# Two-layer transformer trunk with three gated attention branches and gated MLP

A Trainium2 kernel in Tile, and a series of changes to it. Each change is traced through the code, then its result is given.

The kernel runs two layers over 512 tokens of width 1024: a norm, projections for three attention branches C, A and B, sigmoid gates, branch projections, an output projection and an MLP with a short convolution. Each operand of the weight matmuls is split into a high and a low F32R part, and three products are summed in PSUM. A Python scheduler advances generator threads (`dense` for the weight blocks, and preparation, score, transpose and value threads for attention) and emits instructions in the order of an estimated clock. Most large tiles come from `slots`, a FIFO of 32 single-buffer [128, 1024] tags, and the threads wait on `flags` and on `slots.room` or `slots.free` before they take more. Branch B's raw and `V` tiles are parked in DRAM after its projections and reloaded once A is prepared; the framework adds the semaphores from the traced reads and writes.

## The inputs

The reference program's inputs, by name, type and shape:

~~~text
x: float32 [1, 512, 1024]
attn_norm: float32 [2, 1024]
w_in: float32 [2, 1024, 5376]
qn_a: float32 [2, 64]
kn_a: float32 [2, 64]
qn_b: float32 [2, 64]
kn_b: float32 [2, 64]
sinks: float32 [2, 8]
qn_c: float32 [2, 32]
kn_c: float32 [2, 32]
lam_q1: float32 [2, 32]
lam_k1: float32 [2, 32]
lam_q2: float32 [2, 32]
lam_k2: float32 [2, 32]
subln: float32 [2, 64]
w_pa: float32 [2, 256, 1024]
w_pb: float32 [2, 512, 1024]
w_pc: float32 [2, 256, 1024]
w_out: float32 [2, 1024, 1024]
mlp_norm: float32 [2, 1024]
w_up: float32 [2, 1024, 5632]
conv_w: float32 [2, 3, 5632]
conv_b: float32 [2, 5632]
w_down: float32 [2, 2816, 1024]
~~~

## The kernel

This version passes the check below. Parts that the changes do not touch are left out, as marked.

~~~python
import math
from collections import deque
from contextlib import ExitStack
import numpy as np
import concourse.bass as bass
import concourse.tile as tile
from concourse import mybir
from concourse._compat import with_exitstack
F32 = mybir.dt.float32
F32R = mybir.dt.float32r
AF = mybir.ActivationFunctionType
OP = mybir.AluOpType
L = 2
S = 512
D = 1024
TB = 4
DFF = 2816
NFC = DFF // 128
EPS = 1e-6
NEG = -1e30
NSLOT = 32
RAW_BUFS = 2
LOG = None
ORDER = ("QC", "QA", "QB", "gC0", "gC1", "pC0", "pC1", "gA0", "gA1", "pA0", "pA1", "gB0", "gB1", "pB0", "pB1")
CAP = 3.0
POOL_LEAD = 3.0
PRING = 2
UNPARK = 5
PTMAX = 4
QUOTA = 9
NTEMP = 5
COL = {"A": 0, "B": 768, "C": 1536}
GATE0 = {"A": 2304, "B": 3328, "C": 4352}
DH = {"A": 64, "B": 64, "C": 32}
NQ = {"A": 4, "B": 8, "C": 8}
NK = {"A": 4, "B": 2, "C": 8}
GOFF = {"A": 0, "B": 128, "C": 256}
WK = [256, 256, 384, 512]
PKL = 177
VEC = 456
def lam_init(l):
    return 0.8 - 0.6 * float(np.exp(-0.3 * l))
class Slots:
    def __init__(self, pool, n, est):
        self.pool = pool
        self.free = deque(range(n))
        self.of = {}
        self.count = 0
        self.low = n
        self.quota = 0
        self.held = 0
        self.mine = set()
        self.est = est
    def get(self, dtype=F32, held=False):
        i = self.free.popleft()
        self.low = min(self.low, len(self.free))
        self.count += 1
        t = self.pool.tile([128, 1024], dtype, tag=f"slot{i}", name=f"slot{i}_{self.count}")
        self.est.alloc(f"slot{i}", 1, t)
        self.of[id(t)] = (i, t)
        if held:
            self.held += 1
            self.mine.add(id(t))
        return t
    def put(self, *tiles):
        for t in tiles:
            i, _ = self.of.pop(id(t))
            self.free.append(i)
            if id(t) in self.mine:
                self.mine.discard(id(t))
                self.held -= 1
    def keep(self, *tiles):
        for t in tiles:
            self.mine.discard(id(t))
            self.held -= 1
    def settle(self):
        self.mine.clear()
        self.held = 0
        self.quota = 0
    def room(self, n):
        return len(self.free) - max(self.quota - self.held, 0) >= n
class Bufs:
    def __init__(self, pool, name, n, shape, est):
        self.pool, self.name, self.shape, self.est = pool, name, shape, est
        self.free = deque(range(n))
        self.of = {}
        self.last = {}
        self.count = 0
    def get(self, dtype=F32):
        i = self.free.popleft()
        self.count += 1
        nm = f"{self.name}{i}"
        t = self.est.alloc(nm, 1, self.pool.tile(self.shape, dtype, tag=nm, name=f"{nm}_{self.count}"))
        self.of[id(t)] = (i, t)
        self.last[i] = t.tensor.name
        return t
    def put(self, *tiles):
        for t in tiles:
            self.free.append(self.of.pop(id(t))[0])
    def any(self, n=1):
        return len(self.free) >= n
    def when(self, n=1):
        return max(self.est.used.get(self.last.get(i), 0.0) for i in list(self.free)[:n])
class Clocked:
    def __init__(self, est, eng, key):
        self._est, self._eng, self._key = est, eng, key
    def __getattr__(self, op):
        f = getattr(self._eng, op)
        est, key = self._est, self._key
        def run(*args, **kw):
            r = f(*args, **kw)
            est.note(key, op, args, kw)
            if LOG is not None:
                LOG[r.ins.name] = (key, est.last)
            return r
        return run
class Estimate:
    SEM = 0.16
    def __init__(self):
        self.clock = {"PE": 0.0, "ACT": 0.0, "DVE": 0.0, "POOL": 0.0, "SP": 0.0, "DMA": 0.0}
        self.table = None
        self.written = {}
        self.used = {}
        self.pred = {}
        self.rings = {}
    def alloc(self, tag, bufs, t):
        ring = self.rings.setdefault(tag, [])
        ring.append(t.tensor.name)
        if len(ring) > bufs:
            self.pred[t.tensor.name] = ring[-1 - bufs]
        return t
    def alloc_ready(self, tag, bufs, n=1):
        ring = self.rings.get(tag, [])
        i = len(ring) - bufs + n - 1
        return self.used.get(ring[i], 0.0) if i >= 0 else 0.0
    def ready(self, t):
        return self.written.get(t.tensor.name, 0.0) + self.SEM
    def cost(self, key, op, out, ins, kw, args):
# ... lines 139 to 147 left out
        if key == "ACT":
# ... lines 149 to 152 left out
            if op == "activation":
                f = args[2] if len(args) > 2 else kw.get("func")
                kind = {AF.Exp: "exp", AF.Sigmoid: "sig", AF.Silu: "silu", AF.Ln: "ln"}.get(f)
                if kind and kind != self.table:
                    self.table = kind
                    c += 1.28
            return c + (0.09 if "accum_out" in kw else 0.0)
# ... lines 160 to 204 left out
    def __init__(self, gen, prio):
        self.gen, self.prio = gen, prio
        self.cur = None
        self.live = True
        self.step()
    def step(self):
        try:
            self.cur = next(self.gen)
        except StopIteration:
            self.live = False
class Block:
    def __init__(self, tiles, nat, act, evac, n=512, pre=None, need=(), major=0, halves=False,
                 after=None, done=None, room=0):
        self.room = room
        self.tiles = tiles
        self.nat = nat
# ... lines 221 to 223 left out
        self.pre = pre
        self.need = need
        self.major = major
        self.halves = halves
        self.after = after
        self.done = done
@with_exitstack
def trunk(ctx: ExitStack, tc: tile.TileContext, out: bass.AP, a: dict):
    core = tc.nc
    est = Estimate()
    class nc:
        tensor = Clocked(est, core.tensor, "PE")
        vector = Clocked(est, core.vector, "DVE")
        scalar = Clocked(est, core.scalar, "ACT")
        gpsimd = Clocked(est, core.gpsimd, "POOL")
        sync = Clocked(est, core.sync, "SP")
    consts = ctx.enter_context(tc.tile_pool(name="consts", bufs=1))
    hpool = ctx.enter_context(tc.tile_pool(name="hpool", bufs=1))
    wpool = ctx.enter_context(tc.tile_pool(name="wpool", bufs=4))
    spool = ctx.enter_context(tc.tile_pool(name="spool", bufs=1))
    tpool = ctx.enter_context(tc.tile_pool(name="tpool", bufs=1))
    small = ctx.enter_context(tc.tile_pool(name="small", bufs=2))
    pd = ctx.enter_context(tc.tile_pool(name="pd", bufs=4, space=bass.MemoryType.PSUM))
    psc = ctx.enter_context(tc.tile_pool(name="psc", bufs=1, space=bass.MemoryType.PSUM))
    ptp = ctx.enter_context(tc.tile_pool(name="ptp", bufs=1, space=bass.MemoryType.PSUM))
    ctx.enter_context(tc.manual_schedule())
    slots = Slots(spool, NSLOT, est)
    spill = core.dram_tensor("x_spill", (TB, 128, D), F32, kind="Internal").ap()
    parked = core.dram_tensor("b_parked", (5, 128, D), F32, kind="Internal").ap()
    x_in = a["x"].rearrange("b (t p) d -> (b t) p d", p=128)
    o_out = out.rearrange("b (t p) d -> (b t) p d", p=128)
    temps = Bufs(tpool, "temp", NTEMP, [128, 512], est)
    tps = Bufs(ptp, "tp", 2, [128, 4, 128], est)
    sps = Bufs(psc, "s", 2, [128, 512], est)
    def dps():
        return est.alloc("d", 4, pd.tile([128, 512], F32, tag="d", name="d"))
    threads = []
    def spawn(gen, prio):
        t = Thread(gen, prio)
        if t.live:
            threads.append(t)
            threads.sort(key=lambda x: x.prio)
    def copy_any(o, i):
        if est.clock["ACT"] <= est.clock["DVE"] + 0.1:
            nc.scalar.copy(o, i)
        else:
            nc.vector.tensor_copy(o, i)
    def scale_any(o, i, sc):
        if est.clock["ACT"] + 0.2 <= est.clock["DVE"]:
            nc.scalar.activation(o, i, AF.Copy, scale=sc)
        else:
            nc.vector.tensor_scalar(o, i, sc, None, op0=OP.mult)
    def hl(hi, lo, src, acc=None):
        nc.scalar.copy(hi, src)
        nc.vector.tensor_sub(lo, src, hi.bitcast(F32))
    X = [None] * TB
    GB = {}
    def load_x(src, ts=range(TB)):
        for t in ts:
            X[t] = slots.get()
            nc.sync.dma_start(X[t], src[t])
    def load_gain(name, l):
        g = slots.get()
        GB[0] = g
        src = a[name]
        nc.sync.dma_start(g, bass.AP(tensor=src.tensor, offset=src.offset + l * D, ap=[[0, 128], [1, D]]))
    identf = consts.tile([128, 128], F32, name="identf")
    nc.scalar.dma_start(identf, a["c_ident"])
    mfull = consts.tile([128, 640], F32, name="mfull")
    mband = consts.tile([128, 256], F32, name="mband")
    onesf = temps.get()
    vecs = consts.tile([128, L, VEC], F32, name="vecs")
    sinks = vecs[:, :, 320:328]
    nsinks = consts.tile([128, L, 8], F32, name="nsinks")
    mhalf = consts.tile([128, 64], F32, name="mhalf")
    nc.vector.memset(mhalf, -0.5)
    pk = temps.get()
    def rest():
        src = a["vecs"]
        nc.sync.dma_start(vecs, bass.AP(tensor=src.tensor, offset=src.offset, ap=[[0, 128], [VEC, L], [1, VEC]]))
        nc.sync.dma_start(pk[:, :384].rearrange("p (j c) -> p j c", j=3), a["chans"].rearrange("(j p) c -> p j c", p=128))
        nc.sync.dma_start(mfull, a["c_mfull"])
        nc.sync.dma_start(mband, a["c_mband"])
        nc.sync.dma_start(onesf[:, :2], a["c_ones"])
    identr = consts.tile([128, 128], F32R, name="identr")
    nc.vector.tensor_copy(identr, identf)
    onesr = consts.tile([128, 2], F32R, name="onesr")
    lam = consts.tile([128, L], F32, name="lam")
    gsub = consts.tile([128, L], F32, name="gsub")
    packed = consts.tile([128, 384], F32, name="packed")
    def late_consts():
# ... lines 315 to 321 left out
        for l in range(L):
            v = small.tile([128, 2], F32, name="lamd", bufs=1)
            junk = small.tile([128, 32], F32, name="junk", bufs=1)
# ... lines 325 to 328 left out
            e = small.tile([128, 2], F32, name="lame", bufs=1)
            nc.scalar.activation(e, v, AF.Exp)
            nc.vector.tensor_sub(lam[:, l:l + 1], e[:, 0:1], e[:, 1:2])
            nc.vector.tensor_scalar(lam[:, l:l + 1], lam[:, l:l + 1], lam_init(l), None, op0=OP.add)
            nc.vector.tensor_scalar(gsub[:, l:l + 1], packed[:, l * PKL + 176:l * PKL + 177],
                                    1.0 - lam_init(l), None, op0=OP.mult)
        temps.put(onesf, pk)
    def rsqrt(v, n, tag):
        m = 1 if tag == "n" else 64
        r = small.tile([128, m], F32, name="rs" + tag, bufs=2 if tag == "n" else 1)[:, :n]
        nc.gpsimd.tensor_tensor(r, v, mhalf[:, :n], op=OP.pow)
        return r
    H = {}
    XN = {}
    def new_h():
        for i in range(2):
            for j in range(2):
                H[i, j] = hpool.tile([128, 4, 512], F32R, tag=f"h{i}{j}", name=f"h{i}{j}")
    def h_act(k, i):
        return H[i, k // 4][:, k % 4, :]
    def norm_a(t):
        sq = slots.get()
        ss = small.tile([128, 1], F32, name="nss")
        nc.scalar.activation(sq, X[t], AF.Square, accum_out=ss)
        nc.vector.tensor_scalar(ss, ss, 1.0 / D, EPS, op0=OP.mult, op1=OP.add)
        r = rsqrt(ss, 1, "n")
        nc.vector.scalar_tensor_tensor(sq, X[t], r, GB[0], op0=OP.mult, op1=OP.mult)
        XN[t] = sq
    def norm_b(t):
        for j in range(2):
            ps = tps.get()
            for c in range(4):
                nc.tensor.transpose(ps[:, c, :], XN[t][:, (4 * j + c) * 128:(4 * j + c + 1) * 128], identf)
            hi = H[0, j][:, :, t * 128:(t + 1) * 128]
            lo = H[1, j][:, :, t * 128:(t + 1) * 128]
            hl(hi, lo, ps)
            tps.put(ps)
        slots.put(XN.pop(t))
# ... lines 367 to 371 left out
    def cols(w, c0, n, nk):
        s = 1024 // n
        return [([w[:, k:k + s, c0:c0 + n]], list(range(k, k + s))) for k in range(0, nk, s)]
    def up_cols(w, f0):
        return [([w[:, k:k + 2, 0, f0:f0 + 256], w[:, k:k + 2, 1, f0:f0 + 256]], [k, k + 1])
                for k in range(0, 8, 2)]
    blocks = []
    wt = []
    W = {}
    RAW = {}
    state = {"dma": 0, "prep": 0, "fin": 0, "reserve": 0}
    early = {}
    wide = set()
    def ahead():
        return RAW_BUFS if state["prep"] or not wide else RAW_BUFS + len(wide)
    def w_dma(j):
        if early and j in early:
            early.pop(j)()
        src, ks, _ = wt[j]
        raw = slots.get() if j in wide else est.alloc("raw", RAW_BUFS, wpool.tile([128, 1024], F32, tag="raw", name="raw", bufs=RAW_BUFS))
        if len(src) == 1:
            nc.sync.dma_start(raw.rearrange("p (k c) -> p k c", k=len(ks)), src[0])
        else:
            v = raw.rearrange("p (k g c) -> p k g c", k=2, g=2)
            for g in range(2):
                nc.sync.dma_start(v[:, :, g, :], src[g])
        RAW[j] = raw
    def w_prep(j):
        hi = est.alloc("whi", 4, wpool.tile([128, 1024], F32R, tag="whi", name="whi"))
        lo = est.alloc("wlo", 4, wpool.tile([128, 1024], F32R, tag="wlo", name="wlo"))
        raw = RAW.pop(j)
        nc.scalar.copy(hi, raw)
        if threads[1:] and est.clock["POOL"] <= est.clock["PE"] + POOL_LEAD:
            nc.gpsimd.tensor_sub(lo, raw, hi.bitcast(F32))
        else:
            nc.vector.tensor_sub(lo, raw, hi.bitcast(F32))
        if j in wide:
            slots.put(raw)
        W[j] = (hi, lo)
    def pump(lead):
        while state["prep"] < min(state["fin"] + 4, lead, len(wt)):
            while state["dma"] < min(state["prep"] + ahead(), len(wt)):
                w_dma(state["dma"])
                state["dma"] += 1
            w_prep(state["prep"])
            state["prep"] += 1
        while state["dma"] < min(state["prep"] + ahead(), len(wt)):
            w_dma(state["dma"])
            state["dma"] += 1
    def add_block(b):
        b.t0 = len(wt)
        b.id = len(blocks)
        for src, ks in b.tiles:
            wt.append((src, ks, b))
        blocks.append(b)
        return b.id
    fin_blocks = set()
    flags = set()
    def mm6(b, ps, c, j, first, last, s0=0, s1=512):
        hi, lo = W[j]
        ks = wt[j][1]
        n = b.n
        for i, k in enumerate(ks):
            ah, al = b.act(k, 0), b.act(k, 1)
            if b.nat:
                wh, wl = hi[:, i * n:(i + 1) * n], lo[:, i * n:(i + 1) * n]
                sl = slice(c * 128, (c + 1) * 128)
                pr = ((ah[:, sl], wh), (ah[:, sl], wl), (al[:, sl], wh))
                o = ps[:, :n]
            else:
                sl = slice(i * n + c * 128, i * n + (c + 1) * 128)
# ... lines 443 to 445 left out
                o = ps[:, s0:s1]
            for q, (x, y) in enumerate(pr):
                nc.tensor.matmul(o, x, y, start=first and i == 0 and q == 0,
                                 stop=last and i == len(ks) - 1 and q == 2)
    def dense():
        for b in blocks:
            n = len(b.tiles)
            ps = [None] * 4
            def ok(b=b):
                return all(x in flags for x in b.need) and (not b.room or slots.room(b.room))
            def needs(i, c, b=b, ps=ps):
                r = [*W[b.t0 + i]]
                if b.need or i or c:
                    r.append(lambda: b.act(wt[b.t0 + i][1][-1], 1))
                if ps[c] is None:
                    r.append(("d", 4, 1))
                return r
            if b.halves or b.major == n:
                pump(b.t0 + n)
            else:
# ... lines 466 to 469 left out
            if b.halves:
                for h in range(2):
                    for c in range(4):
# ... lines 473 to 476 left out
                        for i in range(n):
                            mm6(b, ps[c], c, b.t0 + i, i == 0, i == n - 1, h * 256, h * 256 + 256)
                            if h == 1 and c == 3:
                                state["fin"] += 1
                                pump(b.t0 + n + 2)
                        if h == 1:
                            b.evac(c, ps[c])
                    if b.after:
                        b.after(h)
            else:
                groups = [[i] for i in range(n - b.major)]
                if b.major:
                    groups.append(list(range(n - b.major, n)))
                first = True
                for g in groups:
                    pump(b.t0 + g[-1] + (3 if len(g) == 1 else 1))
                    for c in range(4):
                        for i in g:
# ... lines 495 to 500 left out
                            if c == 3:
                                state["fin"] += 1
                                if len(g) > 1:
                                    pump(b.t0 + i + 3)
                        if g[-1] == n - 1:
                            b.evac(c, ps[c])
                            if b.after:
                                b.after(c)
            if b.done:
                b.done()
            fin_blocks.add(b.id)
    RW, SS, V, RS, NRS, RK, Y, SIG, M, MH = {}, {}, {}, {}, {}, {}, {}, {}, {}, {}
    def alloc_raw(br, l):
        RW[br] = [slots.get() for _ in range(2)]
        SS[br] = small.tile([128, TB, 16], F32, name="ss", bufs=2)
        RK[br] = small.tile([128, TB, NK[br]], F32, name="rk" + br, bufs=1)
        RS[br] = small.tile([128, TB, NQ[br]], F32, name="rq" + br, bufs=1)
        NRS[br] = small.tile([128, TB, NQ[br]], F32, name="nrq" + br, bufs=1)
    def raw_tb(br, t):
        return RW[br][t // 2][:, (t % 2) * 512:(t % 2) * 512 + 512]
    def sums(br, t, ps, n, g0, dh):
        sq = temps.get()
        nc.scalar.activation(sq[:, :n], ps, AF.Square)
        nc.vector.tensor_reduce(SS[br][:, t, g0:g0 + n // dh], sq[:, :n].rearrange("p (g d) -> p g d", d=dh),
                                axis=mybir.AxisListType.X, op=OP.add)
        temps.put(sq)
    def rstd_tb(br, t, g0, g1):
        nq = NQ[br]
        v = small.tile([128, 16], F32, name="vv")[:, :g1 - g0]
        nc.vector.tensor_scalar(v, SS[br][:, t, g0:g1], 1.0 / DH[br], EPS, op0=OP.mult, op1=OP.add)
        r = small.tile([128, 16], F32, name="rr")[:, :g1 - g0]
        nc.gpsimd.tensor_tensor(r, v, mhalf[:, :g1 - g0], op=OP.pow)
        sc = DH[br] ** -0.5
        if g0 < nq:
            nc.gpsimd.tensor_scalar(RS[br][:, t, :], r[:, :nq], sc, None, op0=OP.mult)
            nc.gpsimd.tensor_scalar(NRS[br][:, t, :], r[:, :nq], -sc, None, op0=OP.mult)
        if g1 > nq:
            nc.gpsimd.tensor_copy(RK[br][:, t, :], r[:, max(nq - g0, 0):])
    def evac_qk(br):
        def f(t, ps):
            nc.scalar.copy(raw_tb(br, t), ps)
            sums(br, t, ps, 512, 0, DH[br])
            rstd_tb(br, t, 0, 512 // DH[br])
        return f
    def alloc_v(br):
        V[br] = (slots.get(F32R), slots.get(F32R))
        if br == "B":
            RW["Bk"] = [slots.get()]
    def evac_v(br):
        def f(t, ps):
            hi, lo = [v[:, t * 256:(t + 1) * 256] for v in V[br]]
            if br == "B":
                nc.scalar.copy(RW["Bk"][0][:, t * 128:(t + 1) * 128], ps[:, :128])
                sums("B", t, ps[:, :128], 128, 8, 64)
                rstd_tb("B", t, 8, 10)
                src = ps[:, 128:256].rearrange("p (g d) -> p g d", d=64)[:, :, None, :].to_broadcast([128, 2, 2, 64])
                hi = hi.rearrange("p (g e d) -> p g e d", g=2, e=2)
                lo = lo.rearrange("p (g e d) -> p g e d", g=2, e=2)
            else:
                src = ps[:, :256]
            hl(hi, lo, src)
        return f
    def park():
        for i, t in enumerate((*RW["B"], RW["Bk"][0], *V["B"])):
            n = 512 if i == 2 else 1024
            nc.sync.dma_start(parked[i][:, :n], t.bitcast(F32)[:, :n])
            slots.put(t)
    def unpark(l):
        yield None, [], lambda: f"prepA1{l}" in flags and slots.room(UNPARK)
        RW["B"] = [slots.get() for _ in range(2)]
        RW["Bk"] = [slots.get()]
        for i, t in enumerate((*RW["B"], RW["Bk"][0])):
            n = 512 if i == 2 else 1024
            nc.sync.dma_start(t[:, :n], parked[i][:, :n])
        flags.add(f"qkB{l}")
        yield None, [], lambda: f"prepB0{l}" in flags and slots.room(2)
        V["B"] = (slots.get(F32R), slots.get(F32R))
        for i, t in enumerate(V["B"]):
            nc.sync.dma_start(t.bitcast(F32), parked[3 + i])
        flags.add(f"vB{l}")
    T12, QS, KS = {}, {}, {}
    def tables(br, l):
        d = DH[br]
        cs = a["c_cs64"] if d == 64 else a["c_cs32"]
        g = vecs[:, l, GOFF[br]:GOFF[br] + 2 * d].rearrange("p (q d) -> p q d", q=2)
        tt = slots.get()
        t1 = tt[:, :TB * 2 * d].rearrange("p (t q d) -> p t q d", t=TB, q=2)
        t2 = tt[:, 512:512 + TB * 2 * d].rearrange("p (t q d) -> p t q d", t=TB, q=2)
        h = d // 2
        for q in range(2):
            nc.scalar.dma_start(t1[:, :, q, :], cs[:, :, 0, :])
            nc.scalar.dma_start(t2[:, :, q, :], cs[:, :, 1, :])
        for q in range(2):
            gs = [g[:, q, None, i * h:(i + 1) * h].to_broadcast([128, TB, h]) for i in range(2)]
            for i in range(2):
                sl = slice(i * h, (i + 1) * h)
                nc.gpsimd.tensor_mul(t1[:, :, q, sl], t1[:, :, q, sl], gs[i])
                nc.gpsimd.tensor_mul(t2[:, :, q, sl], t2[:, :, q, sl], gs[1 - i])
        T12[br] = (tt, t1, t2)
    def rope(br, t, sv, dv, mv, q0, q1):
        h = DH[br] // 2
        n = sv.shape[2]
        _, t1, t2 = T12[br]
        def tab(x, lo, hi):
            return x[:, t, q0:q1, None, lo:hi].to_broadcast([128, q1 - q0, n, hi - lo])
        nc.vector.tensor_mul(dv, sv, tab(t1, 0, 2 * h))
        nc.vector.tensor_mul(mv[:, :, :, :h], sv[:, :, :, h:], tab(t2, 0, h))
        nc.vector.tensor_mul(mv[:, :, :, h:], sv[:, :, :, :h], tab(t2, h, 2 * h))
        nc.vector.tensor_add(dv, dv, mv)
    PARTS = {"C": (4, 4), "A": (2, 4), "B": (4, 2)}
    prepped, pending = {}, {}
    def prep(br, p, l):
        d = DH[br]
        nq, nk2 = PARTS[br]
# ... lines 615 to 622 left out
        def one(t):
            yield "DVE", [RW[br][t // 2], T12[br][0]], lambda: flying[0] < 2 and temps.any(3) and slots.room(1)
            flying[0] += 1
            nat = slots.get(F32R)
            rot, tmp = temps.get(), temps.get()
            if br == "B":
                r4 = [x[:, :256].rearrange("p (q n d) -> p q n d", q=1, d=d) for x in (rot, tmp)]
                sv = raw_tb(br, t)[:, p * 256:(p + 1) * 256].rearrange("p (q n d) -> p q n d", q=1, d=d)
                rope(br, t, sv, *r4, 0, 1)
                yield "DVE", [RW["Bk"][0]], None
                r4 = [x[:, 256:320].rearrange("p (q n d) -> p q n d", q=1, d=d) for x in (rot, tmp)]
                o = t * 128 + p * 64
                sv = RW["Bk"][0][:, o:o + 64].rearrange("p (q n d) -> p q n d", q=1, d=d)
                rope(br, t, sv, *r4, 1, 2)
                rq, rk = rot[:, :256], rot[:, 256:320]
# ... lines 638 to 668 left out
            def move(ps, dst, m):
                for i in range(0, m, 2):
                    yield "ANY", [ps], None
                    o = dst[i // 2].rearrange("p (e t) -> p e t", e=2)[:, :, sl]
                    copy_any(o, ps[:, i:i + 2, :].bitcast(F32))
                prepped[br, p][t] += 1
                tps.put(ps)
            for src, dst, m in ((qn, QS[br, p], nq), (kn, KS[br, p], nk2)):
                yield "PE", [nat, tps], tps.any
                ps = tps.get(F32R)
                for i in range(m):
                    nc.tensor.transpose(ps[:, i, :], src[:, i * 128:(i + 1) * 128], identr)
                spawn(move(ps, dst, m), 1)
            slots.put(nat)
            flying[0] -= 1
            pending[br, p] -= 1
            if p == 1 and pending[br, 1] == 0:
                slots.put(T12.pop(br)[0])
                slots.put(*RW.pop(br))
                if br == "B":
                    slots.put(*RW.pop("Bk"))
        for t in range(TB):
            spawn(one(t), 4 + t)
    def attention(l):
        halves = [(br, p) for br in "CAB" for p in range(2)]
# ... lines 694 to 705 left out
        def width(br, t):
            return 256 if br == "B" else WK[t]
        def maps(br):
            return 4 if br == "B" else 2
        def two(x):
            return x.rearrange("p (e t) -> p e t", e=2)
        def qkeys(u, i):
            br, p, t, h = u
            sl = slice(t * 128, (t + 1) * 128)
            w = width(br, t)
            qs, ks = QS[br, p], KS[br, p]
            if br == "B":
                k0 = max(t - 1, 0) * 128
                return two(qs[i // 2])[:, i % 2, sl], [two(ks[0])[:, e, k0:k0 + w] for e in range(2)]
            if br == "A":
                return two(qs[0])[:, i, sl], [two(ks[i])[:, e, :w] for e in range(2)]
            return two(qs[h % 2])[:, i, sl], [two(ks[h % 2])[:, i, :w]]
        def prep_thread():
            for hi, (br, p) in enumerate(halves):
                nq, nk2 = PARTS[br]
                need = nq // 2 + nk2 // 2 + 1 + (p == 0)
                def ok():
                    before = hi == 0 or (pending.get(halves[hi - 1], 1) == 0 and hi <= st["half"] + 1)
                    return before and f"qk{br}{l}" in flags and slots.room(need)
                yield None, [], ok
                prep(br, p, l)
                flags.add(f"prep{br}{p}{l}")
        def score_thread():
            for ui, u in enumerate(units):
# ... lines 735 to 739 left out
                for j in range(2):
                    def ok():
                        x = prepped.get((br, p))
                        return (x and all(y == 2 for y in x[:last]) and (j or (st["p"] < PRING and slots.free))
                                and sps.any())
                    yield "PE", [sps], ok
                    if j == 0:
# ... lines 747 to 750 left out
                        job = {"mx": small.tile([128, nm], F32, name=f"mx{nm}"),
                               "nb": small.tile([128, nm], F32, name=f"nb{nm}"),
                               "den": small.tile([128, nm], F32, name=f"den{nm}"), "left": 2}
# ... lines 754 to 768 left out
        def soft(ui, job, sc, ps):
# ... lines 770 to 787 left out
            P = PN[ui]
# ... lines 789 to 795 left out
            if br == "B":
                yield "DVE", [job["nb"]], None
                es = small.tile([128, nm], F32, name="es")
# ... lines 799 to 805 left out
            rec = small.tile([128, nm], F32, name=f"rec{nm}")
            nc.vector.reciprocal(rec, job["den"])
            if br == "C":
                rl = small.tile([128, 1], F32, name="rl")
# ... lines 810 to 818 left out
        def spread(ps, hi, lo, src, key):
            yield "ACT", [ps], None
            nc.scalar.copy(hi, src)
            yield "DVE", [hi], None
            nc.vector.tensor_sub(lo, src, hi.bitcast(F32))
            tps.put(ps)
            left[key] -= 1
        def trans_thread():
            for ui, (br, p, t, h) in enumerate(units):
# ... lines 828 to 834 left out
                for kbs in jobs:
                    def ok():
                        n = 2 if br == "C" else 1
                        more = (br == "C" and key in PT) or (st["pt"] + n <= PTMAX and len(slots.free) >= n)
                        return st["n"] > ui and more and tps.any()
# ... lines 840 to 847 left out
                    P = PN[ui]
# ... lines 849 to 877 left out
                    def ok():
                        return (key in PT and left[key] == 0 and f"v{br}{l}" in flags and tps.any()
                                and (t or len(slots.free) >= ny))
# ... lines 881 to 910 left out
        def finish(br, p):
            ny = 2 if br == "B" else 1
            slots.keep(*Y[br][ny * p:ny * p + ny])
            left[br] = left.get(br, 0) + 1
            if left[br] == 2:
                flags.add(f"y{br}{l}")
                if br == "B":
                    slots.settle()
# ... lines 919 to 944 left out
        def subln(p):
# ... lines 946 to 962 left out
            vs = small.tile([128, 8], F32, name="vs")
            nc.vector.tensor_scalar(vs, bank[:, 0, :8], EPS, None, op0=OP.add)
            tps.put(bank)
            rs = small.tile([128, 8], F32, name="rsub")
# ... lines 967 to 970 left out
            for t in range(TB):
                nc.tensor.transpose(bank[:, t, :], v[:, t * 128:(t + 1) * 128], identf)
            yield "DVE", [bank], lambda: slots.free
            nc.vector.scalar_tensor_tensor(yr, yr, gsub[:, l:l + 1], bank.rearrange("p a b -> p (a b)"),
                                           op0=OP.mult, op1=OP.mult)
# ... lines 976 to 982 left out
            finish("C", p)
        spawn(prep_thread(), -1)
        spawn(score_thread(), 3)
        spawn(trans_thread(), 2)
        spawn(value_thread(), 1.5)
    def y_act(br):
        def f(k, i):
            return Y[br][k][:, i * 512:(i + 1) * 512]
        return f
    def evac_gate(br, half):
        def f(c, ps):
            copy_any(SIG[br, half][c // 2][:, (c % 2) * 512:(c % 2) * 512 + 512], ps)
            if c == 3:
                if half == 1 or br == "B":
                    spawn(squash(br, [0, 1] if br != "B" else [half]), 0.2)
        return f
    def squash(br, halves):
        yield "ACT", [SIG[br, h][1] for h in halves], None
        for h in halves:
            for t in SIG[br, h]:
                nc.scalar.activation(t, t, AF.Sigmoid)
            flags.add(f"sig{br}{h}")
    def alloc_sig(br, half):
        def f():
            SIG[br, half] = [slots.get(), slots.get()]
        return f
# ... lines 1009 to 1029 left out
    def m_act(k, i):
        return MH[k][:, i * 512:(i + 1) * 512]
    def evac_res(half, last, final=False):
        def f(t, ps):
            xs = X[t][:, half * 512:(half + 1) * 512]
            nc.vector.tensor_add(xs, xs, ps)
            if final:
                nc.sync.dma_start(o_out[t][:, half * 512:(half + 1) * 512], xs)
                return
            if half == 1:
                if last:
                    nc.sync.dma_start(spill[t], X[t])
                norm_a(t)
        return f
    PP = {}
    CV = {}
    def p_act(k, i):
        return PP[k][:, i * 512:(i + 1) * 512]
    def evac_up(blk, l):
        def f(c, ps):
# ... lines 1050 to 1053 left out
            nc.scalar.activation(cv, ps, AF.Identity, bias=w[3], scale=w[2])
            nc.vector.scalar_tensor_tensor(cv[:, 1:], ps[:, :S - 1], w[1], cv[:, 1:], op0=OP.mult, op1=OP.add)
            nc.vector.scalar_tensor_tensor(cv[:, 2:], ps[:, :S - 2], w[0], cv[:, 2:], op0=OP.mult, op1=OP.add)
            CV[c] = cv
            if c == 1 or c == 2:
# ... lines 1059 to 1069 left out
    for l in range(L):
        lastl = l == L - 1
        def start(l=l):
            if l == 0:
                norm_b(0)
                norm_a(1)
        def after_first(c, l=l):
            if l == 0:
                if c < 3:
                    norm_b(c + 1)
                if c < 2:
                    norm_a(c + 2)
                if c == 3:
                    slots.put(*X)
                    slots.put(GB.pop(0))
                    late_consts()
            elif c == 0:
                norm_b(3)
                slots.put(*X)
                slots.put(GB.pop(0))
        def qkv(br, l=l, start=start, after_first=after_first):
            def pre():
                if br == "C":
                    start()
                alloc_raw(br, l)
            def post():
                if br != "B":
                    flags.add(f"qk{br}{l}")
                if br == "C":
                    attention(l)
            add_block(Block(cols(w_in[l], COL[br], 512, 8), True, h_act, evac_qk(br), pre=pre, done=post, room=2,
                            major=4 if br == "C" else 0, after=after_first if br == "C" else None))
            def done():
                if br == "B":
                    park()
                    spawn(unpark(l), -2)
                else:
                    flags.update((f"qk{br}{l}", f"v{br}{l}"))
            add_block(Block(cols(w_in[l], COL[br] + 512, 256, 8), True, h_act, evac_v(br), n=256,
                            pre=lambda: alloc_v(br), room=3, done=done))
        def GUARD(br, l):
            return (f"prep{br}1{l}",)
        def gate(br, half, l=l):
            add_block(Block(cols(w_in[l], GATE0[br] + half * 512, 512, 8), False, h_act,
                            evac_gate(br, half), pre=alloc_sig(br, half), room=2, need=GUARD(br, l)))
        def project(br, half, l=l):
            def preload():
                if br == "B" and half == 0:
                    load_x(x_in if l == 0 else spill)
                    load_gain("mlp_norm", l)
            add_block(Block(cols(w_p[br][l], half * 512, 512, 4 if br == "B" else 2), False, y_act(br),
                            evac_proj(br, half, l), need=(f"y{br}{l}", f"sig{br}{half}"), pre=preload,
                            done=lambda: flags.discard(f"sig{br}{half}")))
        for step in ORDER:
            if step[0] == "Q":
                qkv(step[1])
            elif step[0] == "g":
                gate(step[1], int(step[2]))
            else:
                project(step[1], int(step[2]))
        att_end = len(blocks)
        for half in range(2):
            def pre_o(half=half):
                if half == 1:
                    new_h()
            def after_o(c):
                if c:
                    norm_b(c - 1)
            def done_o():
                slots.put(*[MH.pop(k) for k in range(8)])
            add_block(Block(cols(w_out[l], half * 512, 512, 8), True, m_act, evac_res(half, False), pre=pre_o,
                            major=4 if half else 0, after=after_o if half else None,
                            done=done_o if half else None))
        for blk in range(NFC // 2):
            def after_u(h):
                if h == 0:
                    norm_b(3)
                    slots.put(GB.pop(0))
            add_block(Block(up_cols(w_up[l], blk * 256), False, h_act, evac_up(blk, l), halves=blk == 0,
                            after=after_u if blk == 0 else None))
        for half in range(2):
            def pre_d(half=half, l=l):
                if half == 1 and l < L - 1:
                    load_gain("attn_norm", l + 1)
                    new_h()
            def done_d(l=l):
                slots.put(*[PP.pop(k) for k in range(NFC)])
            add_block(Block(cols(w_down[l], half * 512, 512, NFC), True, p_act,
                            evac_res(half, True, final=lastl), pre=pre_d,
                            major=4 if half else 0, after=after_o if half and not lastl else None,
                            done=done_d if half else None))
    load_x(x_in, [0])
    load_gain("attn_norm", 0)
    wide.update((2, 3))
    early[4] = lambda: load_x(x_in, [1, 2])
    early[5] = lambda: load_x(x_in, [3])
    early[6] = rest
    pump(0)
    new_h()
    norm_a(0)
    spawn(dense(), 100)
    def ready(y):
        eng, needs, _ = y
        r = 0.0
        for x in needs:
            if callable(x):
                x = x()
            r = max(r, x.when() if isinstance(x, Bufs) else est.alloc_ready(*x) if isinstance(x, tuple) else est.ready(x))
        return r
    def eng_clock(eng):
        if eng == "ANY":
            return min(est.clock["ACT"], est.clock["DVE"])
        return est.clock[eng]
    def advance(th):
        th.step()
        if not th.live:
            threads.remove(th)
    while threads:
        now = est.clock["PE"]
        pes, others, free = [], [], None
# ... lines 1190 to 1207 left out
        if best is None and pes:
            best = min(pes, key=lambda x: x[0])
        limit = best[0] if best else 1e30
        pick = None
# ... lines 1212 to 1216 left out
        if pick is None and best is None:
            pick = min(others, key=lambda x: max(x[0], eng_clock(x[1].cur[0])))[1]
        advance(pick or best[1])
def _tables(dim):
    e = np.arange(0, dim, 2, dtype=np.float32) / np.float32(dim)
    inv = (np.float32(1.0) / (np.float64(10000.0) ** e.astype(np.float64)).astype(np.float32)).astype(np.float32)
    ang = (np.arange(S, dtype=np.float32)[:, None] * inv[None, :]).astype(np.float64)
    c, s = np.cos(ang), np.sin(ang)
    t = np.stack([np.concatenate([c, c], 1), np.concatenate([-s, s], 1)], 1).astype(np.float32)
    return np.ascontiguousarray(t.reshape(TB, 128, 2, dim).transpose(1, 0, 2, 3))
def _constants():
    p = np.arange(128)[:, None]
    c = np.arange(640)[None, :]
    mfull = np.where(c - 384 <= p, 0.0, NEG).astype(np.float32)
    j = np.arange(256)[None, :]
    mband = np.where((j > p) & (j - 128 <= p), 0.0, NEG).astype(np.float32)
    ones = np.kron(np.eye(2), np.full((64, 1), 1.0 / 64)).astype(np.float32)
    return {"c_ident": np.eye(128, dtype=np.float32), "c_mfull": mfull, "c_mband": mband,
            "c_ones": ones, "c_cs64": _tables(64), "c_cs32": _tables(32)}
_INS = ["x", "attn_norm", "w_in", "w_pa", "w_pb", "w_pc", "w_out", "mlp_norm", "w_up", "w_down"]
_VECS = ["qn_a", "kn_a", "qn_b", "kn_b", "qn_c", "kn_c", "sinks", "lam_q1", "lam_q2", "lam_k1", "lam_k2"]
def _layout(inputs):
    host = {n: np.ascontiguousarray(inputs[n]) for n in _INS}
    a = {n: np.asarray(inputs[n]) for n in (*_VECS, "conv_w", "conv_b", "subln")}
    host["vecs"] = np.ascontiguousarray(np.concatenate([a[n] for n in _VECS], axis=1))
    rows = []
    for l in range(L):
        rows += [a["conv_w"][l].reshape(-1, 128), a["conv_b"][l].reshape(-1, 128), np.tile(a["subln"][l:l + 1], (1, 2))]
    rows.append(np.zeros((384 - L * PKL, 128), np.float32))
    host["chans"] = np.ascontiguousarray(np.concatenate(rows))
    host.update(_constants())
    return host
def kernel(**inputs):
# ... lines 1250 to 1253 left out
    for n, v in _layout(inputs).items():
        arrays["in_" + n] = v
        aps[n] = nc.dram_tensor("in_" + n, v.shape, mybir.dt.from_np(v.dtype), kind="ExternalInput").ap()
    o = nc.dram_tensor("out_0", (1, S, D), F32, kind="ExternalOutput").ap()
# ... lines 1258 to 1262 left out
~~~

## The check

Each version is built for the chip and then run in the instruction-level simulator with its race detector on. The run must end, and the outputs must be finite and agree with the reference within bounds. A version can fail by a data race (a PSUM bank conflict among them), a semaphore race, a deadlock, NaN or inf, wrong values, a read of memory that it has not written, or a refusal by the build. The simulator fills memory that was never written with NaN and refuses most reads of bytes that still belong to an earlier tile. Tile gives a tile its slot at its first write; tiles of one tag take their slots in the order in which the code first writes them, while other ready work may be reordered; a deadlock over slots is found when the kernel is built.

## Change 1, to the kernel above

~~~diff
--- before.py
+++ after.py
@@ -21,7 +21,7 @@
 NSLOT = 32
 RAW_BUFS = 2
 LOG = None
-ORDER = ("QC", "QA", "QB", "gC0", "gC1", "pC0", "pC1", "gA0", "gA1", "pA0", "pA1", "gB0", "gB1", "pB0", "pB1")
+ORDER = ("QC", "QA", "gC0", "gC1", "pC0", "pC1", "QB", "gA0", "gA1", "pA0", "pA1", "gB0", "gB1", "pB0", "pB1")
 CAP = 3.0
 POOL_LEAD = 3.0
 PRING = 2
~~~

The change moves `QB` in `ORDER` from directly after `QA` to after `pC1`, so branch B's projections are issued behind the C gates and projections. Two things are to be checked: whether the `room=2` and `room=3` waits of the `QB` blocks can still be met from `slots` at the new place, and whether `unpark` reads `parked` only after that layer's `park` has written it.

`ok` only polls, and a `QB` block takes its slots once `slots.room(b.room)` holds: two in `alloc_raw`, then two for `V["B"]` and one for `RW["Bk"]`. `QA` has set A's `qk` and `v` flags, so A's threads run while `dense` stands here, and B's preparation cannot start before `unpark` sets its flag. Live are A's raw pair, its `V` pair, one `T12` tile, score operands of 3 + 3 and two `nat` tiles, 13 in all; C's projected 1024 x 512 values fill four more. A's `PRING` 2, `PTMAX` 4 and two `Y` tiles fit inside `QUOTA` = 9. So 32 - 17 - 9 = 6 covers two, and the remaining 4 covers three.

`done` calls `park()` and then `spawn(unpark(l), -2)`, so each write of `parked` is traced before its read, over the same `:n` columns. The Trainium skill, page "DMA: Bandwidth & Descriptors", orders dependent DMAs by the completion semaphore, which the framework derives from that dependency. Layer 1 parks only after layer 0's `pB0`, which needed the reload.

Verdict: it passes the check.

Result: the version passed the check.

## Change 2, to the kernel above

~~~diff
--- before.py
+++ after.py
@@ -560,24 +560,6 @@
                 src = ps[:, :256]
             hl(hi, lo, src)
         return f
-    def park():
-        for i, t in enumerate((*RW["B"], RW["Bk"][0], *V["B"])):
-            n = 512 if i == 2 else 1024
-            nc.sync.dma_start(parked[i][:, :n], t.bitcast(F32)[:, :n])
-            slots.put(t)
-    def unpark(l):
-        yield None, [], lambda: f"prepA1{l}" in flags and slots.room(UNPARK)
-        RW["B"] = [slots.get() for _ in range(2)]
-        RW["Bk"] = [slots.get()]
-        for i, t in enumerate((*RW["B"], RW["Bk"][0])):
-            n = 512 if i == 2 else 1024
-            nc.sync.dma_start(t[:, :n], parked[i][:, :n])
-        flags.add(f"qkB{l}")
-        yield None, [], lambda: f"prepB0{l}" in flags and slots.room(2)
-        V["B"] = (slots.get(F32R), slots.get(F32R))
-        for i, t in enumerate(V["B"]):
-            nc.sync.dma_start(t.bitcast(F32), parked[3 + i])
-        flags.add(f"vB{l}")
     T12, QS, KS = {}, {}, {}
     def tables(br, l):
         d = DH[br]
@@ -1098,13 +1080,9 @@
                 if br == "C":
                     attention(l)
             add_block(Block(cols(w_in[l], COL[br], 512, 8), True, h_act, evac_qk(br), pre=pre, done=post, room=2,
-                            major=4 if br == "C" else 0, after=after_first if br == "C" else None))
+                            need=(f"prepA1{l}",) if br == "B" else (), major=4 if br == "C" else 0, after=after_first if br == "C" else None))
             def done():
-                if br == "B":
-                    park()
-                    spawn(unpark(l), -2)
-                else:
-                    flags.update((f"qk{br}{l}", f"v{br}{l}"))
+                flags.update((f"qk{br}{l}", f"v{br}{l}"))
             add_block(Block(cols(w_in[l], COL[br] + 512, 256, 8), True, h_act, evac_v(br), n=256,
                             pre=lambda: alloc_v(br), room=3, done=done))
         def GUARD(br, l):
~~~

The change removes `park` and `unpark`, keeps branch B's tiles in `slots`, and makes the first `QB` block wait for `prepA1`. Two things are to be checked: whether `prepA1` can be reached while `dense` stands at `QB`, ahead of all gates and projections, and whether `slots` has room for B's raw and `V` tiles beside what attention then holds.

`QC` and `QA` precede `QB`, and their `done` sets the `qk` and `v` flags of C and A. None of the printed waits of the preparation, score, transpose and value threads names a gate or projection. The A1 step asks for `slots.room(4)`. Then C's and A's `V` hold 4, A's raw pair 2, `T12` 1, A0's operands 3 and `Y["C"]` 2, so 12. With all `QUOTA` = 9 withheld, 11 remain, and `prepA1` is set while `dense` waits.

At `QB` add A1's operands 3 and two `nat` tiles: 17. `hi <= st["half"] + 1` keeps the operands to two halves, and no `SIG` tile exists, since the gates come later. A's `PRING` 2, `PTMAX` 4 and two `Y` tiles fit in the nine. 32 - 17 - 9 = 6 meets `room=2`; after `alloc_raw`, 4 meets `room=3`. `qkB` is set only in the second block's `done`, after `evac_v` has filled `RW["Bk"]`, so the tiles in `slots` serve B directly. Past `QB` no printed thread wait names a flag that a later block sets, so attention can drain to its `Y` tiles, at most 2 + 2 + 4, and the gates' `room=2` is then met.

Verdict: it passes the check.

Result: the version passed the check.

## Change 3, on top of change 1

~~~diff
--- before.py
+++ after.py
@@ -562,18 +562,16 @@
         return f
     def park():
         for i, t in enumerate((*RW["B"], RW["Bk"][0], *V["B"])):
-            n = 512 if i == 2 else 1024
-            nc.sync.dma_start(parked[i][:, :n], t.bitcast(F32)[:, :n])
+            nc.sync.dma_start(parked[i], t.bitcast(F32))
             slots.put(t)
     def unpark(l):
         yield None, [], lambda: f"prepA1{l}" in flags and slots.room(UNPARK)
         RW["B"] = [slots.get() for _ in range(2)]
         RW["Bk"] = [slots.get()]
         for i, t in enumerate((*RW["B"], RW["Bk"][0])):
-            n = 512 if i == 2 else 1024
-            nc.sync.dma_start(t[:, :n], parked[i][:, :n])
+            nc.sync.dma_start(t, parked[i])
         flags.add(f"qkB{l}")
-        yield None, [], lambda: f"prepB0{l}" in flags and slots.room(2)
+        yield None, [], lambda: f"prepB1{l}" in flags and slots.room(2)
         V["B"] = (slots.get(F32R), slots.get(F32R))
         for i, t in enumerate(V["B"]):
             nc.sync.dma_start(t.bitcast(F32), parked[3 + i])
~~~

The change makes `park` and `unpark` transfer full 1024-column tiles for all five B buffers, and delays the `V["B"]` reload from `prepB0` to `prepB1`. Two things are to be checked: whether `prepB1` can be set while the value thread still waits for `vB`, and whether `evac_v` and `evac_qk` write every column of the tiles that `park` now reads.

The B1 step of `prep_thread` needs `pending` of B0 at 0, `qkB`, `slots.room(need)` and `hi <= st["half"] + 1` with `hi` = 5. B0 has index 4, so that clause asks that B0 be reached. `unpark` sets `qkB` before its second wait, and `rope` reads raw tiles and the `T12` tables, not `V`. Of the printed waits only the value step's names `vB`, so `prepB1` comes without it and no circle forms.

`evac_qk` fills both `RW["B"]` tiles, 2 x 512 columns each, and `evac_v` fills each `V["B"]` tile with 4 x 256. For `RW["Bk"][0]`, `evac_v` makes four copies of 128 columns, 0 to 511, yet `park` at `i` = 2 now reads all 1024. Before that tile come more than 32 gets: X, gain, wide and norm tiles 11, `QC` and `QA` 8, C's preparation 17, `SIG` 4. The FIFO therefore hands out a used slot, and columns 512 to 1023 still belong to its earlier tile. The simulator refuses that read. A chip would only carry unused bytes, since `rope` stops at column 511.

Verdict: it reads memory that it has not written, or goes out of bounds.

Result: the version read memory that it had not written, or went out of bounds.

~~~text
RuntimeError: Attempt to read data for sbuf tensor slot19_120_2700 (id: 439) accessed memory that's potentially conflicting with
  - slot19_103_2203 (line 58, id: 368)
~~~

## Change 4, on top of change 2

~~~diff
--- before.py
+++ after.py
@@ -21,11 +21,10 @@
 NSLOT = 32
 RAW_BUFS = 2
 LOG = None
-ORDER = ("QC", "QA", "QB", "gC0", "gC1", "pC0", "pC1", "gA0", "gA1", "pA0", "pA1", "gB0", "gB1", "pB0", "pB1")
+ORDER = ("QC", "QA", "gC0", "gC1", "pC0", "pC1", "QB", "gA0", "gA1", "pA0", "pA1", "gB0", "gB1", "pB0", "pB1")
 CAP = 3.0
 POOL_LEAD = 3.0
 PRING = 2
-UNPARK = 5
 PTMAX = 4
 QUOTA = 9
 NTEMP = 5
@@ -249,7 +248,6 @@
     ctx.enter_context(tc.manual_schedule())
     slots = Slots(spool, NSLOT, est)
     spill = core.dram_tensor("x_spill", (TB, 128, D), F32, kind="Internal").ap()
-    parked = core.dram_tensor("b_parked", (5, 128, D), F32, kind="Internal").ap()
     x_in = a["x"].rearrange("b (t p) d -> (b t) p d", p=128)
     o_out = out.rearrange("b (t p) d -> (b t) p d", p=128)
     temps = Bufs(tpool, "temp", NTEMP, [128, 512], est)
~~~

The change moves `QB` behind `pC1` in `ORDER` and deletes the `UNPARK` constant and the `parked` DRAM tensor. Two things are to be checked: whether the C gates and projections can finish, and `prepA1` be set, with the slots available before `QB`, and whether the `room` waits of the `QB` blocks can be met before `gA0` and the later blocks free anything.

Only `park` and `unpark` used `parked` and `UNPARK`, and both are already gone from the version it starts from. The C gates need `prepC1` and two slots each. C's raw pair 2, `T12` 1, `V` 2 and operands 8, A's raw pair and `V` 4, and two `nat` tiles make 19; with `QUOTA` = 9 withheld, 4 remain for the two `SIG` pairs. `pC0` and `pC1` need `yC` and the `sig` flags, which the attention threads and `squash` set. A's preparation waits on `qkA` from `QA`, on the half index and on slots, so `prepA1` needs nothing from `QB`. At the A1 step both `V` pairs, A's raw pair, `T12`, A0's three operands, `Y["C"]` 2 and the two `SIG` pairs make 16, so 7 remain for its `slots.room(4)`.

At `QB`, A holds its raw pair 2, `V` 2, `T12` 1, operands 3 + 3 and two `nat` tiles: 13. C's projected 1024 x 512 values fill four slots. The rings `PRING` 2 and `PTMAX` 4 and A's two `Y` tiles stay inside the nine. 32 - 17 - 9 = 6 meets `room=2`, and 4 then meets `room=3`. `one` also returns A's `nat`, raw and `T12` tiles without `dense`, so neither wait depends on `gA0`. After `QB` no printed thread wait names a flag that a later block sets, so attention can drain and the A and B gates get their room.

Verdict: it passes the check.

Result: the version passed the check.

## Change 5, on top of change 4

~~~diff
--- before.py
+++ after.py
@@ -21,7 +21,7 @@
 NSLOT = 32
 RAW_BUFS = 2
 LOG = None
-ORDER = ("QC", "QA", "gC0", "gC1", "pC0", "pC1", "QB", "gA0", "gA1", "pA0", "pA1", "gB0", "gB1", "pB0", "pB1")
+ORDER = ("QC", "QA", "QB", "gC0", "gC1", "pC0", "pC1", "gA0", "gA1", "pA0", "pA1", "gB0", "gB1", "pB0", "pB1")
 CAP = 3.0
 POOL_LEAD = 3.0
 PRING = 2
~~~

The change moves `QB` in `ORDER` back to directly after `QA`, while its first block still needs `prepA1` and nothing is parked. Two things are to be checked: whether the attention threads can set `prepA1` while `dense` waits at `QB` before any gate or projection, and whether `slots` can hold B's raw and `V` tiles alongside the live C and A tiles.

With `QB` third, the blocks ahead of it are `QC` and `QA`, which set the `qk` and `v` flags of C and A. The steps of `prep_thread` then ask for room of 6, 5, 5 and 4. Before C1 the live tiles are C's raw pair, `T12` and `V`, C0's four operands, and A's raw and `V` pairs: 13, so 10 remain with `QUOTA` = 9 withheld. Before A1 they are both `V` pairs, A's raw pair, `T12`, A0's three operands and `Y["C"]`: 12, so 11 remain. The printed thread waits name no `sig` flag and no projection, so `prepA1` is set while `dense` stands.

At `QB` A1's three operands and two `nat` tiles bring the count to 17; no `SIG` tile or projected output exists yet. `PRING` 2, `PTMAX` 4 and A's two `Y` tiles lie within the nine. Six slots remain for `room=2`, and four for `room=3`. `done` then sets `qkB` and `vB`, so B's attention starts from tiles already in `slots`. The printed thread waits name no flag of a later block, so attention can drain to its `Y` tiles, at most 2 + 2 + 4, and the gates' `room=2` is then met.

Verdict: it passes the check.

Result: the version passed the check.

## Change 6, on top of change 4

~~~diff
--- before.py
+++ after.py
@@ -408,12 +408,12 @@
         W[j] = (hi, lo)
     def pump(lead):
         while state["prep"] < min(state["fin"] + 4, lead, len(wt)):
-            while state["dma"] < min(state["prep"] + ahead(), len(wt)):
+            while state["dma"] < min(state["prep"] + RAW_BUFS, len(wt)):
                 w_dma(state["dma"])
                 state["dma"] += 1
             w_prep(state["prep"])
             state["prep"] += 1
-        while state["dma"] < min(state["prep"] + ahead(), len(wt)):
+        while state["dma"] < min(state["prep"] + RAW_BUFS, len(wt)):
             w_dma(state["dma"])
             state["dma"] += 1
     def add_block(b):
~~~

The change bounds both DMA loops of `pump` by `RAW_BUFS` instead of `ahead()`, so `pump(0)` issues two weight loads rather than four. Two things are to be checked: whether the `early` loads of `X[1]` to `X[3]` and `rest` are still issued before their first readers, and whether the `wide` tiles 2 and 3 still take and return their slots without conflict.

`ahead()` differs from `RAW_BUFS` only while `state["prep"]` is 0, so the diff acts only at the start. `pump(0)` now loads tiles 0 and 1. Block 0 has four tiles and `major=4`, so `dense` opens with `pump(4)`: prep 0, load 2, prep 1, load 3, prep 2, load 4, prep 3, load 5. Loads 4 and 5 fire `early[4]` and `early[5]`. The call ends with `prep` = 4 and `dma` = 6, the same state as with four early loads, and between `pump(0)` and it only `new_h()` and `norm_a(0)` run, which read `X[0]` and the gain. Every later reader, and `rest` at load 6, sees an unchanged sequence.

Each wide tile is taken in `w_dma` and returned by `slots.put(raw)` in its own `w_prep`. When tile 3 is taken, `X[0]`, the gain, the norm tile and tile 2 are live: with tile 3, five of 32 slots. `free` is a FIFO, so `X[1]` to `X[3]` receive fresh slots 5 to 7. The third `raw` tile comes after `w_prep(0)` has read the first.

Verdict: it passes the check.

Result: the version passed the check.
